# A change to a kernel

A Trainium2 kernel in raw Bass. Each change is traced through the code before it is run; then its result is given, and at the end why.

## The inputs

From the reference program:

~~~python
D_MODEL = 1024
BATCH = 1
SEQ = 1024
DEPTH = 1
N_MEM = 256
EPS = 1e-5
NEG_INF = -1e30
H_A = 8
HD_A = 64
D_A = H_A * HD_A
WIN_DIL = ((128, 1), (512, 4), (2048, 16))
BLK = 128
D_B = D_MODEL - D_A
S5_CH = 16
S5_G = D_B // S5_CH
S5_P = 64
D_IN = 3 * D_A + D_B
NUM_BUCKETS = 32
REL_MAX_DIST = 2048
H_X = 4
HD_X = 128
D_X = H_X * HD_X
N_EXPERTS = 32
TOP_K = 4
D_FF = D_MODEL
SWIGLU_ALPHA = 1.702
SWIGLU_LIMIT = 7.0
MOE_BLOCK = 128
kernel_name = "hybrid_dilated_s5_moe_trunk"
_drawn_inputs = setup_inputs
def setup_inputs(seed: int = 0) -> dict:
    key = jax.random.key(seed)
    ks = iter(jax.random.split(key, 40))
    def nrm(shape, scale):
        return scale * jax.random.normal(next(ks), shape, jnp.float32)
    def gain(shape):
        return 1.0 + nrm(shape, 0.01)
    L = DEPTH
    n_idx = jnp.arange(S5_P, dtype=jnp.float32)
    return {
        "x": nrm((BATCH, SEQ, D_MODEL), 1.0),
        "mem": nrm((BATCH, N_MEM, D_MODEL), 1.0),
        "rel_bias": nrm((NUM_BUCKETS, H_A), 0.2),
        "norm_mix": gain((L, D_MODEL)),
        "w_in": nrm((L, D_MODEL, D_IN), D_MODEL ** -0.5),
        "s5_a_re": -0.5 + nrm((L, S5_G, S5_P), 0.01),
        "s5_a_im": math.pi * n_idx + nrm((L, S5_G, S5_P), 0.01),
        "s5_b_re": nrm((L, S5_G, S5_P, S5_CH), (2 * S5_CH) ** -0.5),
        "s5_b_im": nrm((L, S5_G, S5_P, S5_CH), (2 * S5_CH) ** -0.5),
        "s5_c_re": nrm((L, S5_G, S5_CH, S5_P), (2 * S5_P) ** -0.5),
        "s5_c_im": nrm((L, S5_G, S5_CH, S5_P), (2 * S5_P) ** -0.5),
        "s5_log_dt": jax.random.uniform(next(ks), (L, S5_G), jnp.float32,
                                        math.log(1e-3), math.log(1e-1)),
        "s5_d": nrm((L, D_B), 1.0),
        "w_glu": nrm((L, D_B, D_B), D_B ** -0.5),
        "b_glu": nrm((L, D_B), 0.01),
        "g_out_attn": gain((L, D_A)),
        "g_out_ssm": gain((L, D_B)),
        "w_out": nrm((L, D_MODEL, D_MODEL), D_MODEL ** -0.5),
        "norm_xattn": gain((L, D_MODEL)),
        "norm_mem": gain((L, D_MODEL)),
        "w_xq": nrm((L, D_MODEL, D_X), D_MODEL ** -0.5),
        "w_xkv": nrm((L, D_MODEL, 2 * D_X), D_MODEL ** -0.5),
        "w_xo": nrm((L, D_X, D_MODEL), D_X ** -0.5),
        "norm_moe": gain((L, D_MODEL)),
        "w_router": nrm((L, D_MODEL, N_EXPERTS), D_MODEL ** -0.5),
        "b_router": nrm((L, N_EXPERTS), 0.01),
        "w1": nrm((L, N_EXPERTS, D_MODEL, 2 * D_FF), D_MODEL ** -0.5),
        "b1": nrm((L, N_EXPERTS, 2 * D_FF), 0.01),
        "w2": nrm((L, N_EXPERTS, D_FF, D_MODEL), D_FF ** -0.5),
        "b2": nrm((L, N_EXPERTS, D_MODEL), 0.01),
        "norm_final": gain((D_MODEL,)),
    }
def setup_inputs(seed=0):
    import zlib
    import numpy as np
    out = dict(_drawn_inputs(seed))
    spreads = {}
    factors = {'s5_a_re': 64.0,
     'b_glu': 5.786,
     'g_out_attn': 3.736,
     'g_out_ssm': 3.739,
     'norm_xattn': 8.0,
     'norm_mem': 8.0,
     'b1': 64.0,
     'b2': 64.0,
     'norm_final': 30.762,
     'norm_moe': 8.0,
     'b_router': 8.0}
    for name, (base, spread) in spreads.items():
        noise = np.random.default_rng([zlib.crc32(name.encode()), seed]).standard_normal(out[name].shape)
        drawn = base * np.exp(spread * noise) if base else spread * noise
        out[name] = __import__('jax').numpy.asarray(drawn.astype(out[name].dtype))
    for name, factor in factors.items():
        out[name] = (out[name] * factor).astype(out[name].dtype)
    return out
~~~

## The kernel

This version passes the check below. Parts that the changes do not touch are left out, as marked.

~~~python
import math
from collections import namedtuple
from contextlib import ExitStack
import numpy as np
# ... lines 5 to 11 stand in the diff
ALU = mybir.AluOpType
AX = mybir.AxisListType
P = 128
D = 1024
S = 1024
NB = S // P
KC = D // P
EPS = 1e-5
NEG = -1e30
H_A, HD_A = 8, 64
D_A = H_A * HD_A
WIN_DIL = ((128, 1), (512, 4), (2048, 16))
NUM_BUCKETS, REL_MAX = 32, 2048
D_B = D - D_A
MB = D_B // P
CH = 16
G = D_B // CH
ST = 64
T = 8
J = S // T
N_MEM, H_X, HD_X = 256, 4, 128
E, TOPK, F = 32, 4, 1024
LIMIT, ALPHA = 7.0, 1.702
# ... lines 35 to 42 stand in the diff
ONEHOT_ROWS = NUM_BUCKETS + 1
def shape_constants():
    dist = S - 1 - np.arange(LINE)
    n = np.maximum(dist, 0)
    exact = NUM_BUCKETS // 2
    nf = np.maximum(n, 1).astype(np.float32)
    scale = np.float32(math.log(REL_MAX / exact))
    large = exact + (np.log(nf / np.float32(exact)) / scale * np.float32(NUM_BUCKETS - exact)).astype(np.int32)
    bucket = np.where(n < exact, n, np.minimum(large, NUM_BUCKETS - 1))
    held = sum(((dist % d == 0) & (dist >= 0) & (dist <= w)).astype(np.float64) for w, d in WIN_DIL)
    table = np.zeros((ONEHOT_ROWS, LINE), np.float32)
    table[bucket, np.arange(LINE)] = 1.0
    table[NUM_BUCKETS] = np.where(held > 0, np.log(np.maximum(held, 1)), NEG)
    return table
class Chain:
    def __init__(self, eng, sem):
        self.eng, self.sem, self.n = eng, sem, 0
    def step(self, ins):
        self.n += 1
        ins.then_inc(self.sem, 1)
        return self.n
    def link(self, ins):
        self.eng.wait_ge(self.sem, self.step(ins))
def memory(nc, ctx):
    m = {}
    def at(name, kib, shape, dt=F32):
        t = nc.alloc_sbuf_tensor_at(name, shape, dt, offset=BASE + int(kib * KB))
        m[name] = t
        return t
# ... lines 72 to 89 left out
    small("g_moe", [P, KC])
# ... lines 91 to 156 left out
    at("oT", 187, [P, H_X, S])
    at("junkd", 203, [P, D])
    at("wr", 112, [P, KC, E])
    at("br", 113.5, [1, E])
    at("logit", 152.5, [P, NB, E])
    at("top8", 154, [P, NB, 8])
    at("idx8", 154.5, [P, NB, 8], U32)
    at("idxf", 155, [P, NB, 8])
    at("gates", 155.5, [P, NB, 8])
    at("gsum", 156, [P, 2, NB])
    at("m4", 156.25, [P, NB, TOPK, E])
    at("maskE", 160.5, [P, NB, E])
    at("rank", 161.5, [P, NB, E])
    at("pref", 162.5, [P, NB + 1, E])
    at("tri", 164, [P, P])
    at("iota_e", 164.5, [P, E])
    at("iota_w", 165, [P, WIN])
    at("dest", 166, [P, 4, NB * TOPK])
    at("desti", 166.75, [P, 2, NB * TOPK], I32)
    at("tok1", 167.25, [P, NB])
    at("dumpid", 167.5, [P, WIN])
    at("lo", 187, [P, 4, P])
# ... lines 179 to 192 stand in the diff
    at("idx_g", 171, [P, WIN], I32)
# ... lines 194 to 200 stand in the diff
    at("glu", 198, [P, 2, 2, WIN])
    at("lin", 202, [P, 2, 2, WIN])
    at("fin", 0, [P, NB, D])
    at("fout", 80, [P, NB, D])
    at("gfin", 112, [P, D])
    at("jf", 116, [P, D])
    m["ps"] = ctx.enter_context(nc.psum_tensor("ps", [P, 8, 512], F32))
    return namedtuple("Memory", m)(**m)
def chunked(w, cols):
    return w[:, cols].rearrange("(k p) n -> p k n", p=P)
def root(nc, m, ch, col, width, n=1):
    cols = slice(col, col + n)
    ch.link(nc.gpsimd.tensor_scalar(m.ss[:, cols], m.ss[:, cols], width * EPS, None, ALU.add))
    ch.link(nc.gpsimd.tensor_tensor(m.rs[:, cols], m.ss[:, cols], m.half[:, 0:1].to_broadcast([P, n]), ALU.pow))
    return nc.gpsimd.tensor_scalar(m.rs[:, cols], m.rs[:, cols], math.sqrt(width), None, ALU.mult)
def phase_a(nc, block, m, a, sem):
    x_in = [sem(f"x_in{b}") for b in range(NB)]
    mem_in, par_in, c_in, b_in, gain_in, bn_in = (sem(n) for n in ("mem_in", "par_in", "c_in", "b_in", "gain_in", "bn_in"))
    w_in = [sem(f"wa_in{i}") for i in range(6)]
    ident_ok, squared, rooted, scaled, transposed = (sem(n) for n in ("ident_ok", "squared", "rooted", "scaled", "transposed"))
    tr_act, tr_dve, pj_act, pj_dve, grouped = (sem(n) for n in ("tr_act", "tr_dve", "pj_act", "pj_dve", "grouped"))
    u_out, lam_ok, lam_act, s5_step, act_step, prep_ok = (sem(n) for n in ("u_out", "lam_ok", "lam_act", "s5_step", "act_step", "prep_ok"))
    lam_inv = sem("lam_inv")
    units = [(a.w_in, slice(3 * D_A, 4 * D_A)), (a.w_in, slice(D_A, 2 * D_A)), (a.w_in, slice(2 * D_A, 3 * D_A)),
             (a.w_in, slice(0, D_A)), (a.w_xkv, slice(0, 512)), (a.w_xkv, slice(512, 1024))]
    PRM, CRE, B1G, B2G, MEMG = 16, 17, 19, 20, 21
    @block.sync
    def _(sp):
        sp.dma_start(m.xrow[:, 0], a.x[0:P]).then_inc(x_in[0], 16)
        for b in range(1, NB):
            sp.dma_start(m.xrow[:, b], a.x[b * P:(b + 1) * P]).then_inc(x_in[b], 16)
            if b in (3, 7):
                n = b // 4
                sp.dma_start(m.wa0[:] if n == 0 else m.wa1[:], chunked(*units[n])).then_inc(w_in[n], 16)
        sp.wait_ge(transposed, 16)
        sp.dma_start(m.memrow[:], a.mem.rearrange("(b p) d -> p b d", p=P)).then_inc(mem_in, 16)
        for n in range(2, 6):
            sp.wait_ge(grouped, 8 * (n - 1))
            sp.dma_start((m.wa0 if n % 2 == 0 else m.wa1)[:], chunked(*units[n])).then_inc(w_in[n], 16)
# ... lines 240 to 244 left out
    def tr_evac(j, out_scale):
        bank = m.ps[:, j % 4, :]
# ... lines 247 to 249 left out
        if j == PRM:
            return m.prm[:, :, :], m.ps[:, j % 4, 0:P].rearrange("p (q g) -> p q g", g=G), None
# ... lines 252 to 255 left out
        if j == B2G:
            return m.b2T[:, :], m.ps[:, j % 4, 0:256], None
        k = j - MEMG
        return m.memT[:, k, :], m.ps[:, j % 4, 0:N_MEM], m.g_mem[:, k:k + 1]
    def proj_dst(i):
        bank = m.ps[:, 4 + i % 4, :]
# ... lines 262 to 273 left out
        if i < 36:
            return m.kmT[:, i - 32, :], m.ps[:, 4 + i % 4, 0:N_MEM], 1.0
        return m.vm[:, i - 36, :], bank, 1.0
    @block.scalar
    def _(act):
        for dst, src in ((m.g_mix, a.norm_mix), (m.g_x, a.norm_xattn), (m.g_mem, a.norm_mem), (m.g_moe, a.norm_moe),
                         (m.g_oa, a.g_out_attn), (m.g_ob, a.g_out_ssm), (m.bglu, a.b_glu)):
            act.dma_start(dst[:], src.rearrange("(k p) -> p k", p=P)).then_inc(gain_in, 16)
# ... lines 282 to 284 left out
        for r, src in enumerate((a.s5_c_re, a.s5_c_im)):
            for dup in range(2):
                act.dma_start(m.Cn[:, :, r, dup * ST:(dup + 1) * ST],
                              src.rearrange("g c p -> (g c) p").rearrange("(i q) p -> q i p", i=4)).then_inc(c_in, 16)
        for r, src in enumerate((a.s5_b_re, a.s5_b_im)):
            for dup in range(2):
                act.dma_start(m.Bri[dup * ST:(dup + 1) * ST, r], src.rearrange("g p c -> p g c")).then_inc(b_in, 16)
# ... lines 292 to 300 left out
        def evac_tr(j):
            act.wait_ge(transposed, j + 1)
            dst, src, g = tr_evac(j, None)
            nc.scalar.activation(dst, src, ACT.Copy if g is None else ACT.Identity, **({} if g is None else {"scale": g})).then_inc(tr_act, 1)
        def evac_pj(i):
# ... lines 306 to 308 left out
            dst, src, s = proj_dst(i)
            nc.scalar.activation(dst, src, ACT.Copy, scale=s).then_inc(pj_act, 1)
# ... lines 311 to 335 left out
    def _(dve):
# ... lines 337 to 339 left out
        def evac_tr(j):
            dve.wait_ge(transposed, j + 1)
            dst, src, g = tr_evac(j, None)
            if g is None:
                nc.vector.tensor_copy(dst, src).then_inc(tr_dve, 1)
            else:
                nc.vector.tensor_scalar(dst, src, g, None, ALU.mult).then_inc(tr_dve, 1)
        def evac_pj(i):
# ... lines 348 to 350 left out
            dst, src, s = proj_dst(i)
            nc.vector.tensor_scalar(dst, src, s, None, ALU.mult).then_inc(pj_dve, 1)
# ... lines 353 to 373 left out
    def _(pe):
# ... lines 375 to 378 left out
        def put(j, sources, width=P):
            free_bank(j)
            for i, src in enumerate(sources):
                rows = src.shape[0]
                last = nc.tensor.transpose(m.ps[:, j % 4, i * width:i * width + rows], src, m.ident[0:rows, 0:rows])
            last.then_inc(transposed, 1)
# ... lines 385 to 397 left out
        def project(weights, moving, width):
# ... lines 399 to 401 left out
            for k in range(KC):
                last = nc.tensor.matmul(m.ps[:, 4 + i % 4, 0:width], weights(k), moving(k), start=(k == 0), stop=(k == KC - 1))
            group[0] += 1
            return last.then_inc(grouped, 1)
        pe.wait_ge(tr_act, 8)
        pe.wait_ge(tr_dve, 8)
        for n in range(4):
            w = m.wa0 if n % 2 == 0 else m.wa1
            pe.wait_ge(w_in[n], 16)
# ... lines 411 to 423 left out
        pe.wait_ge(w_in[4], 16)
        for c in range(H_X):
            project(lambda k: m.wa0[:, k, c * P:(c + 1) * P], lambda k: m.memT[:, k, :], N_MEM)
        pe.wait_ge(w_in[5], 16)
# ... lines 428 to 430 left out
    def _(pool):
        nc.gpsimd.memset(m.ident[:], 0.0).then_inc(ident_ok, 1)
        pool.wait_ge(ident_ok, 1)
        nc.gpsimd.affine_select(out=m.ident[:], in_=m.ident[:], compare_op=ALU.not_equal, fill=1.0, base=0,
# ... lines 435 to 447 left out
        pool.sem_inc(lam_ok, 1)
# ... lines 449 to 454 left out
        ch.link(ts(lam[:, 10, :], lam[:, 10, :], MAGIC, None, ALU.subtract))
        src = lam[:, 4, :]
        for c in (c1, c2, c3):
            ch.link(ts(lam[:, 11, :], lam[:, 10, :], c, None, ALU.mult))
            ch.link(tt(lam[:, 6, :], src, lam[:, 11, :], ALU.subtract))
            src = lam[:, 6, :]
# ... lines 461 to 466 left out
        pool.sem_inc(lam_ok, 1)
# ... lines 468 to 474 left out
        pool.sem_inc(lam_ok, 1)
# ... lines 476 to 482 left out
        ch.link(tt(lam[:, 7, :], lam[:, 7, :], lam[:, 8, :], ALU.subtract))
# ... lines 484 to 488 left out
        pool.sem_inc(prep_ok, 1)
# ... lines 490 to 496 left out
        for n in range(1, T):
# ... lines 498 to 500 left out
            ch.link(tt(Pw[:, n + 1, 0, :], t0, t1, ALU.subtract))
# ... lines 502 to 504 left out
        up, dn = slice(0, ST), slice(ST, P)
        for dst, half, part, sign in ((F12[up, 0], up, 0, 1.0), (F12[dn, 0], dn, 1, -1.0), (F12[up, 1], up, 1, -1.0),
                                      (F12[dn, 1], dn, 0, -1.0)):
            ch.link(ts(dst, Pw[half, :, part, :], sign, None, ALU.mult))
        for dst, half, part, sign in ((G12[up, 0], up, 0, 1.0), (G12[dn, 0], dn, 1, 1.0), (G12[up, 1], up, 1, -1.0),
                                      (G12[dn, 1], dn, 0, 1.0)):
            ch.link(ts(dst, Pw[half, 0:T, part, :], sign, None, ALU.mult))
# ... lines 512 to 522 left out
        ch.link(tt(m.bb[:, 0], s0, s1, ALU.subtract))
# ... lines 524 to 541 left out
def phase_b(nc, block, m, a, sem):
# ... lines 543 to 547 left out
    def copied(eng, i):
        eng.wait_ge(b_dve if evac_by[i] == "dve" else b_act, evac_by[:i + 1].count(evac_by[i]))
# ... lines 550 to 565 left out
    def evac(eng, engine, i):
        eng.wait_ge(bst, i + 1)
        bank = m.ps[:, i % 6, :].rearrange("p (g n) -> p g n", g=4)
        done = b_act if evac_by[i] == "act" else b_dve
        copy = (lambda dst, src: nc.scalar.activation(dst, src, ACT.Copy)) if evac_by[i] == "act" else nc.vector.tensor_copy
# ... lines 571 to 576 left out
        elif i < Y0:
            if i < V0 + 2:
                eng.wait_ge(k_out, 16)
                eng.wait_ge(pad_out, 16)
            r, q = divmod(i - V0, 8)
            copy(m.V[:, 1:J + 1, r, 4 * q:4 * q + 4], bank.rearrange("p g j -> p j g")).then_inc(done, 1)
        else:
            if i == Y0:
                eng.wait_ge(b_act, evac_by.count("act"))
            for n in range(4):
                g = 4 * (i - Y0) + n
                last = nc.vector.scalar_tensor_tensor(out=m.Y1[:, g, :], in0=m.U[:, g, :], scalar=m.dskip[:, g:g + 1],
                                                      in1=bank[:, n, :], op0=ALU.mult, op1=ALU.add)
            last.then_inc(done, 1)
# ... lines 591 to 602 left out
    def _(dve):
        for n in range(3):
            dve.wait_ge(line_mm, n + 1)
            nc.vector.tensor_copy(m.line[:, n * 384:(n + 1) * 384], m.ps[0:H_A, 6 + n % 2, 0:384]).then_inc(line_ok, 1)
# ... lines 607 to 611 left out
    def _(pe):
        def group(i, emit):
            if i >= 6:
                copied(pe, i - 6)
            for n in range(4):
                last = emit(n, m.ps[:, i % 6, n * P:(n + 1) * P])
            last.then_inc(bst, 1)
        pe.wait_ge(oh_in, 32)
        pe.wait_ge(ones_row, 1)
        for n in range(3):
            if n == 2:
                pe.wait_ge(line_ok, 1)
            nc.tensor.matmul(m.ps[0:H_A, 6 + n % 2, 0:384], m.rb[:], m.ohb[:, n * 384:(n + 1) * 384],
# ... lines 625 to 646 left out
def phase_c(nc, block, m, a, sem):
    bias_in = [sem(f"bias_in{h}") for h in range(H_A)]
    scored, maxed, exped, probs_t, probs_copied, valued, normed, c_step, scan_step = (
        sem(n) for n in ("scored", "maxed", "exped", "probs_t", "probs_copied", "valued", "normed", "c_step", "scan_step"))
# ... lines 651 to 653 left out
    before = [sum(halves[:i]) for i in range(N + 1)]
    @block.sync
    def _(sp):
        for h in range(H_A):
            src = bass.AP(a.skew_dram.tensor, h * P * (LINE + 1) + P - 1, [[LINE, P], [1, S]])
            sp.dma_start(m.bias[:, h, :], src).then_inc(bias_in[h], 16)
    @block.tensor
    def _(pe):
        def scores(i):
# ... lines 663 to 665 left out
            rows = slice(HD_A * (h % 2), HD_A * (h % 2) + HD_A)
            keys = P * (q + 1)
            for lo in range(0, keys, 512):
                n = min(512, keys - lo)
                last = nc.tensor.matmul(m.ps[:, 2 * (i % 2) + lo // 512, 0:n], m.qT[rows, h // 2, q * P:(q + 1) * P],
                                        m.kT[rows, h // 2, lo:lo + n], start=True, stop=True)
            last.then_inc(scored, 1)
        scores(0)
        for i, (h, q) in enumerate(tiles):
# ... lines 675 to 677 left out
            for n in range(halves[i]):
# ... lines 679 to 681 left out
                for kb in range(4 * n, min(4 * n + 4, q + 1)):
                    last = nc.tensor.transpose(m.ps[:, 4 + g % 2, (kb % 4) * P:(kb % 4 + 1) * P],
                                               m.pr[:, i % 2, kb * P:(kb + 1) * P], m.ident[:])
                last.then_inc(probs_t, 1)
            if i >= 2:
                pe.wait_ge(normed, i - 1)
            for n in range(halves[i]):
                g = before[i] + n
                pe.wait_ge(probs_copied, g + 1)
                for kb in range(4 * n, min(4 * n + 4, q + 1)):
                    last = nc.tensor.matmul(m.ps[:, 6 + i % 2, 0:HD_A], m.prT[:, g % 2, (kb % 4) * P:(kb % 4 + 1) * P],
                                            m.v[:, kb, h * HD_A:(h + 1) * HD_A], start=(kb == 0), stop=(kb == q))
            last.then_inc(valued, 1)
    @block.vector
    def _(dve):
        ch = Chain(dve, c_step)
        def normalise(i):
# ... lines 699 to 702 left out
            nc.vector.tensor_scalar(m.ya[:, q, h * HD_A:(h + 1) * HD_A], m.ps[:, 6 + i % 2, 0:HD_A], den, None,
                                    ALU.mult).then_inc(normed, 1)
        for i, (h, q) in enumerate(tiles):
# ... lines 706 to 712 left out
            flat = m.ps[:, 2 * (i % 2):2 * (i % 2) + 2, :].rearrange("p b n -> p (b n)")
            ch.link(nc.vector.tensor_tensor_reduce(out=m.sc[:, i % 2, 0:keys], in0=flat[:, 0:keys],
                                                   in1=m.bias[:, h, P * (NB - 1 - q):S], scale=1.0, scalar=-3.0e38,
# ... lines 716 to 721 left out
    def _(act):
        for i, (h, q) in enumerate(tiles):
# ... lines 724 to 731 left out
            for n in range(halves[i]):
# ... lines 733 to 738 left out
                cols = P * min(4, q + 1 - 4 * n)
                nc.scalar.activation(m.prT[:, g % 2, 0:cols], m.ps[:, 4 + g % 2, 0:cols], ACT.Copy).then_inc(probs_copied, 1)
# ... lines 741 to 756 left out
def phase_d(nc, block, m, a, sem):
# ... lines 758 to 761 left out
        sem(n) for n in ("gelued", "sq_a", "sq_b", "sq_h", "rooted_d", "step_pool", "step_dve", "step_act"))
    gated, scaled_b, h_ready, xn_ready, maxed_x, exped_x, px_ready, y_added = (
        sem(n) for n in ("gated", "scaled_b", "h_ready", "xn_ready", "maxed_x", "exped_x", "px_ready", "y_added"))
    groups, at = [], {}
    def plan(name, count, by):
        at[name] = len(groups)
        groups.extend(by if isinstance(by, list) else [by] * count)
    both = ["act", "dve"]
# ... lines 770 to 784 left out
    def bank(i):
        return m.ps[:, i % 8, :]
    def copied(eng, i):
        eng.wait_ge(d_dve if groups[i] == "dve" else d_act, groups[:i + 1].count(groups[i]))
    def scaled_copy(who, i, dst, src, g):
        if who == "act":
            nc.scalar.activation(dst, src, ACT.Identity, scale=g).then_inc(d_act, 1)
        else:
            nc.vector.tensor_scalar(dst, src, g, None, ALU.mult).then_inc(d_dve, 1)
    def spread_copy(who, eng, name, i):
# ... lines 795 to 797 left out
        eng.wait_ge(filled, n + 1)
# ... lines 799 to 810 left out
    def _(sp):
        sp.dma_start(m.h[:], a.x.rearrange("(b p) d -> p b d", p=P)).then_inc(h_in, 16)
        for n in range(2):
            sp.dma_start((m.wd1, m.wd2)[n][:], chunked(a.w_out, slice(512 * n, 512 * n + 512))).then_inc(wout_in[n], 16)
# ... lines 815 to 821 left out
        sp.dma_start(m.wd0[:], chunked(a.w_xq, slice(0, 512))).then_inc(wxq_in, 16)
# ... lines 823 to 826 left out
    def _(pe):
        count = [0]
        def group(emit):
            i = count[0]
# ... lines 831 to 833 left out
            count[0] += 1
        def product(weights, moving, width, kc):
            def emit(out):
                for k in range(kc):
                    last = nc.tensor.matmul(out[:, 0:width], weights(k), moving(k), start=(k == 0), stop=(k == kc - 1))
                return last
            group(emit)
        def transposes(sources):
            def emit(out):
                for n, src in enumerate(sources):
                    last = nc.tensor.transpose(out[:, n * P:(n + 1) * P], src, m.ident[:])
                return last
            group(emit)
        def emit_y(q):
            def emit(out):
                for n in range(4):
                    last = nc.tensor.matmul(out[:, n * P:(n + 1) * P], m.Cp[:, 4 * q + n, CH:CH + P], m.V[:, 0:J, 0, 4 * q + n],
                                            start=True, stop=True)
                return last
# ... lines 853 to 862 left out
        for b in range(NB):
            for n in range(2):
                product(lambda k: m.yaT[:, k, b * P:(b + 1) * P], lambda k: (m.wd1, m.wd2)[n][:, k, :], 512, 4)
# ... lines 866 to 868 left out
        for c in range(MB):
            for half in range(2):
                product(lambda k: m.wd0[:, k, c * P:(c + 1) * P], lambda k: yflat[:, k, half * 512:(half + 1) * 512], 512, MB)
        pe.wait_ge(sq_b, MB)
        def emit_ss(out):
            for b in range(NB):
                for c in range(MB):
                    last = nc.tensor.matmul(out[:, b:b + 1], m.sq[:, c, b * P:(b + 1) * P], m.ones[:, 0:1], start=(c == 0), stop=(c == MB - 1))
            return last
        group(emit_ss)
        pe.wait_ge(scaled_b, MB)
        for b in range(NB):
            for n in range(2):
                product(lambda k: m.ybT[:, k, b * P:(b + 1) * P], lambda k: (m.wd1, m.wd2)[n][:, 4 + k, :], 512, 4)
# ... lines 883 to 889 left out
        for c in range(H_X):
            for half in range(2):
                product(lambda k: m.wd0[:, k, c * P:(c + 1) * P], lambda k: m.hT[:, k, half * 512:(half + 1) * 512], 512, KC)
        copied(pe, at["XQ"] + 6)
        copied(pe, at["XQ"] + 7)
        for blk in range(9):
            if blk < 8:
                hd, half = blocks[blk]
                for n in range(4):
                    q = 4 * half + n
                    product(lambda k: m.qxT[:, hd, q * P:(q + 1) * P], lambda k: m.kmT[:, hd, :], N_MEM, 1)
            if blk:
# ... lines 902 to 907 left out
                product(lambda k: m.vm[:, k, hd * P:(hd + 1) * P], lambda k: m.pxT[:, k, :], 512, 2)
# ... lines 909 to 911 left out
        for b in range(NB):
            for n in range(2):
                product(lambda k: m.oT[:, k, b * P:(b + 1) * P], lambda k: wxo[:, k, n * 512:(n + 1) * 512], 512, H_X)
    @block.vector
    def _(dve):
# ... lines 917 to 924 left out
        def add_to_h(name, i, col):
# ... lines 926 to 928 left out
            if col is None:
# ... lines 930 to 999 left out
    def _(act):
# ... lines 1001 to 1009 left out
        act.sem_inc(sq_a, 1)
        copied(act, at["YA"] + 7)
        for i in range(8):
            c, half = divmod(i, 2)
            act.wait_ge(filled, at["GL"] + i + 1)
            nc.scalar.activation(m.gate_s[:, c, half * 512:(half + 1) * 512], bank(at["GL"] + i), ACT.Sigmoid,
# ... lines 1016 to 1019 left out
        for b in range(NB):
            copied(act, at["PB"] + 2 * b + 1)
            ch.link(nc.scalar.activation(m.junkd[:], m.h[:, b], ACT.Square, accum_out=m.ss[:, b:b + 1]))
            act.sem_inc(sq_h, 1)
# ... lines 1024 to 1027 left out
        def exps(blk):
            for n in range(4):
# ... lines 1030 to 1033 left out
                ch.link(nc.scalar.activation(m.px[:, i % 8, :], bank(at[("S", blk)] + n)[:, 0:N_MEM], ACT.Exp, scale=scale_x,
                                             bias=m.negx[:, i % 8:i % 8 + 1], accum_out=m.denx[:, i % 8:i % 8 + 1]))
                act.sem_inc(exped_x, 1)
                act.sem_inc(d_act, 1)
# ... lines 1038 to 1056 left out
def phase_e(nc, block, m, a, sem):
# ... lines 1058 to 1063 left out
    def copied(eng, i):
        if i < HT + 16:
            eng.wait_ge(e_act if i % 2 == 0 else e_dve, i // 2 + 1)
        else:
            eng.wait_ge(e_dve, 8 + i - LG + 1)
    def bank(i):
        return m.ps[:, i % 8, :]
    @block.sync
    def _(sp):
        sp.dma_start(a.acc_dram[0:S].rearrange("(b p) d -> p b d", p=P), m.h[:]).then_inc(acc_out, 16)
        sp.dma_start(a.acc_dram[S:S + WIN].rearrange("(b p) d -> p b d", p=P), m.h[:, 0:WIN // P]).then_inc(acc_out, 16)
# ... lines 1075 to 1080 left out
    def _(act):
# ... lines 1082 to 1084 left out
        for b in range(NB):
            ch.link(nc.scalar.activation(m.junkd[:], m.h[:, b], ACT.Square, accum_out=m.ss[:, b:b + 1]))
            act.sem_inc(sq3, 1)
        for i in range(0, 16, 2):
            half, k = divmod(i, 8)
            act.wait_ge(filled, i + 1)
            nc.scalar.activation(m.hT[:, k, half * 512:(half + 1) * 512], bank(i), ACT.Identity, scale=m.g_moe[:, k:k + 1]).then_inc(e_act, 1)
# ... lines 1092 to 1094 left out
    def _(pe):
        for half in range(2):
            pe.wait_ge(xn3, 4 * (half + 1))
            for k in range(KC):
# ... lines 1099 to 1101 left out
                for n in range(4):
                    last = nc.tensor.transpose(bank(i)[:, n * P:(n + 1) * P], (m.xn, m.xnb)[half][:, n, k * P:(k + 1) * P], m.ident[:])
                last.then_inc(filled, 1)
# ... lines 1105 to 1107 left out
        for b in range(NB):
# ... lines 1109 to 1111 left out
            last = nc.tensor.matmul(out, m.ones[0:1, :], m.br[:], start=False, stop=True)
        last.then_inc(filled, 1)
# ... lines 1114 to 1123 left out
    def _(dve):
# ... lines 1125 to 1130 left out
        for i in range(1, 16, 2):
            half, k = divmod(i, 8)
            dve.wait_ge(filled, i + 1)
            v.tensor_scalar(m.hT[:, k, half * 512:(half + 1) * 512], bank(i), m.g_moe[:, k:k + 1], None, ALU.mult).then_inc(e_dve, 1)
# ... lines 1135 to 1137 left out
        for b in range(NB):
            last = v.max(m.top8[:, b, :], m.logit[:, b, :])
            ch.step(last)
# ... lines 1141 to 1143 left out
        v.tensor_tensor(m.gates[:, :, 0:TOPK], m.top8[:, :, 0:TOPK], m.top8[:, :, 0:1].to_broadcast([P, NB, TOPK]),
                        ALU.subtract).then_inc(diffed, 1)
# ... lines 1146 to 1166 left out
        dve.sem_inc(e_dve, 2)
# ... lines 1168 to 1176 left out
        ch.link(v.tensor_tensor(rk, rk, lof, ALU.subtract))
# ... lines 1178 to 1199 left out
    def _(pool):
        ch = Chain(pool, step_pool)
        g = nc.gpsimd
        g.memset(m.tri[:], 1.0).then_inc(consts, 1)
        g.iota(m.iota_e[:], [[1, E]], base=0, channel_multiplier=0, allow_small_or_imprecise_dtypes=True)
        g.iota(m.iota_w[:], [[1, WIN]], base=0, channel_multiplier=0, allow_small_or_imprecise_dtypes=True).then_inc(consts, 1)
        g.iota(m.tok1[:], [[P, NB]], base=1, channel_multiplier=1, allow_small_or_imprecise_dtypes=True)
        g.iota(m.dumpid[:], [[0, WIN // 2], [P, 2]], base=DUMP + 1, channel_multiplier=1, allow_small_or_imprecise_dtypes=True).then_inc(consts, 1)
        pool.wait_ge(consts, 1)
        g.affine_select(out=m.tri[:], in_=m.tri[:], compare_op=ALU.is_gt, fill=0.0, base=0, pattern=[[1, P]],
                        channel_multiplier=-1).then_inc(consts, 1)
        for b in range(NB):
            pool.wait_ge(sq3, b + 1)
            root(nc, m, ch, b, D).then_inc(root3, 1)
def each_task(eng, m, name, body):
    done, count = eng.alloc_register(f"tasks_{name}"), eng.alloc_register(f"count_{name}")
    eng.reg_mov(done, 0)
    with eng.Fori(0, E) as e:
        eng.reg_load(count, m.cnt_i[0:1, bass.ds(e, 1)])
        with eng.Fori(0, NWIN) as w:
            left = eng.snap(eng.snap(count, min_val=0, max_val=S) - w * WIN)
            with eng.If(left > 0):
                body(e, w, eng.snap(done, min_val=0, max_val=E * NWIN), left)
                eng.reg_add(done, done, 1)
    return done
# ... lines 1225 to 1245 stand in the diff
        with eng.If(left > P):
            body(WIN)
    @block.sync
    def _(sp):
        def body(e, w, n, left):
            for s in range(SLOTS):
                if s < L1S:
                    lo = F * (s % 2) + WIN * (s // 2)
                    src = a.w1[bass.ds(e, 1), :, lo:lo + WIN]
                    sp.wait_ge(l1_full, n * JF + 2 * (s // 2) + 2)
                else:
                    lo = WIN * (s - L1S)
                    src = a.w2[bass.ds(e, 1), :, lo:lo + WIN]
                    sp.wait_ge(l2_full, n * KC + 2 * (s - L1S) + 2)
                sp.dma_start(m.we[s][:], src.rearrange("o (k p) n -> p (o k) n", p=P)).then_inc(w_in[s], 16)
        each_task(sp, m, "sp", body)
    @block.gpsimd
    def _(pool):
        g = nc.gpsimd
        for buf in (m.xg0, m.xg1, m.outT):
            g.memset(buf[:], 0.0).then_inc(init_f, 1)
        g.iota(m.sx[:], [[P, 2]], base=DUMP, channel_multiplier=1).then_inc(init_f, 1)
        pool.wait_ge(init_f, 4)
        pool.sem_inc(rows_out, 1)
        before, gathers1, scatters1 = (pool.alloc_register(r) for r in ("left_before", "gathers1", "scatters1"))
        for r in (before, gathers1, scatters1):
            pool.reg_mov(r, 0)
        xg, orow = (m.xg0, m.xg1), (m.orow0, m.orow1)
        last_row, last_token = pool.to_reg(S + WIN - 1), pool.to_reg(S - 1)
        def value(r, top):
            return pool.snap(r, min_val=0, max_val=top)
# ... lines 1277 to 1283 stand in the diff
            with pool.If(value(before, S) > P):
# ... lines 1285 to 1292 stand in the diff
            pool.indirect_dma_start(xg[half][:], None, a.xn_dram, bass.IndirectOffsetOnAxis(m.gx[:, half:half + 1], 0),
                                    bounds_check=last_token, oob_is_err=False).then_inc(gathered[half], 16)
        def body(e, w, n, left):
            pool.wait_ge(x_full, n * 4 + 1)
            g.tensor_copy(m.gx[:], m.idx_g[:, bass.ds(e * 8 + w * 2, 2)]).then_inc(idx_step, 1)
            pool.wait_ge(idx_step, n * 2 + 1)
            pool.sem_inc(pool_seen, 1)
            gather(0)
            with pool.If(left > P):
                gather(1)
                pool.wait_ge(gathered[1], value(gathers1, E * NWIN) * 16 + 16)
# ... lines 1304 to 1312 stand in the diff
        done = each_task(pool, m, "pool", body)
        scatter_last(pool.snap(done, min_val=0, max_val=E * NWIN))
    @block.tensor
    def _(pe):
        pe.sem_inc(l1_full, JF)
        pe.sem_inc(l2_full, KC)
        pe.sem_inc(x_full, 1)
        pe.wait_ge(init_f, 4)
# ... lines 1321 to 1344 stand in the diff
            pe.wait_ge(o_ready, n * 4 + 1)
            count = parts(width)
# ... lines 1347 to 1353 stand in the diff
                        last = nc.tensor.transpose(m.ps[:, q % 2, width * i + P * half:width * i + P * half + P], (m.xg0, m.xg1)[half][:, k * P:(k + 1) * P], m.ident[:])
                last.then_inc(x_full, 4 // count)
        def transposes_out(n, width):
            pe.wait_ge(biased, n * KC + KC)
            count = parts(width)
            for o in range(count):
                half, q = divmod(o, 2)
                if o >= 2:
                    pe.wait_ge(o_ready, n * 4 + o)
                for i in range(4):
                    last = nc.tensor.transpose(m.ps[:, o % 2, P * i:P * i + P], m.outT[:, 4 * q + i, half * P:half * P + P], m.ident[:])
# ... lines 1365 to 1395 stand in the diff
        n = pe.snap(done, min_val=0, max_val=E * NWIN)
        by_width(pe, pe.snap(before, min_val=0, max_val=S), lambda width: transposes_out(n, width))
    @block.vector
    def _(dve):
# ... lines 1400 to 1406 stand in the diff
            if i == 0:
                dve.wait_ge(acted, n * 4 + j // 2 + 1)
            dve.wait_ge(l1_full, n * JF + JF + j + 1)
# ... lines 1410 to 1444 stand in the diff
        def body(e, w, n, left):
            by_width(dve, left, lambda C: body_of(e, n, C))
        dve.wait_ge(init_f, 4)
        lin_bias = m.b1T[:].rearrange("p (e h j) -> p e h j", h=2, j=JF)[:, :, 1, :]
        v.tensor_scalar(lin_bias, lin_bias, 1.0, None, ALU.add).then_inc(psum_init, 1)
        dve.wait_ge(psum_init, 2)
        each_task(dve, m, "dve", body)
    @block.scalar
    def _(act):
        act.sem_inc(o_ready, 1)
        before, column = act.alloc_register("before_act"), act.alloc_register("column_act")
        act.reg_mov(before, 0)
# ... lines 1457 to 1470 stand in the diff
            count = parts(width)
            act.wait_ge(rows_out, n + 1)
            for o in range(count):
                half, q = divmod(o, 2)
                act.wait_ge(o_full, n * 4 + (o + 1) * (4 // count))
                act.sem_inc(act_seen, 1)
                nc.scalar.activation((m.orow0, m.orow1)[half][:, q * 512:(q + 1) * 512], m.ps[:, o % 2, :], ACT.Identity,
# ... lines 1478 to 1502 stand in the diff
            act.reg_mov(column, e * 8 + w * 2)
        done = each_task(act, m, "act", body)
        n = act.snap(done, min_val=0, max_val=E * NWIN)
        by_width(act, act.snap(before, min_val=0, max_val=S), lambda width: rows_of(n, width, warm=False))
def phase_g(nc, block, m, a, sem):
    f_in, f_out, g_in = [sem(f"f_in{b}") for b in range(NB)], sem("f_out"), sem("g_in")
    sq_f, root_f, fin_ok, step_g, act_g = (sem(n) for n in ("sq_f", "root_f", "fin_ok", "step_g", "act_g"))
    @block.sync
    def _(sp):
        for b in range(NB):
            sp.dma_start(m.fin[:, b], a.acc_dram[b * P:(b + 1) * P]).then_inc(f_in[b], 16)
        for b in range(NB):
            sp.wait_ge(fin_ok, b + 1)
            sp.dma_start(a.out[0, b * P:(b + 1) * P], m.fout[:, b]).then_inc(f_out, 16)
        sp.wait_ge(f_out, 16 * NB)
    @block.scalar
    def _(act):
        ch = Chain(act, act_g)
        act.dma_start(m.gfin[:], a.norm_final.rearrange("(a n) -> a n", a=1).to_broadcast([P, D])).then_inc(g_in, 16)
        for b in range(NB):
            act.wait_ge(f_in[b], 16)
            ch.link(nc.scalar.activation(m.jf[:], m.fin[:, b], ACT.Square, accum_out=m.ss[:, b:b + 1]))
            act.sem_inc(sq_f, 1)
# ... lines 1526 to 1538 left out
_SCRATCH = {"u_dram": (D_B, S), "kp_dram": (CH, G, 240), "line_dram": (H_A, LINE), "skew_dram": (H_A, P, LINE + 1), "y_dram": (G, CH, T, J),
            "xn_dram": (S, D), "acc_dram": (S + WIN, D)}
# ... lines 1541 to 1548 left out
            def sem(name):
                held.append(nc.alloc_semaphore(name=name))
                return held[-1]
# ... lines 1552 to 1556 left out
_STACKED = ("norm_mix", "w_in", "s5_a_re", "s5_a_im", "s5_b_re", "s5_b_im", "s5_c_re", "s5_c_im", "s5_log_dt", "s5_d",
# ... lines 1558 to 1560 left out
def kernel(**inputs):
# ... lines 1562 to 1567 left out
    for name in _INS:
        arr = _np.ascontiguousarray(inputs[name])
        arrays[f"in_{name}"] = arr
        ap = nc.dram_tensor(f"in_{name}", arr.shape, _mybir.dt.from_np(arr.dtype), kind="ExternalInput").ap()
        aps[name] = ap[0] if name in _STACKED else ap
    arrays["in_onehot"] = shape_constants()
    aps["onehot"] = nc.dram_tensor("in_onehot", (ONEHOT_ROWS, LINE), F32, kind="ExternalInput").ap()
    aps["out"] = nc.dram_tensor("out_0", (1, S, D), F32, kind="ExternalOutput").ap()
# ... lines 1576 to 1578 left out
~~~

## The check

Each version is built for the chip and then run in the instruction-level simulator with its race detector on. The run must end, and the outputs must be finite and agree with the reference within bounds. A version can fail by a data race, a semaphore race, a deadlock, NaN or inf, wrong values, a read of memory that it has not written, or a refusal by the build. The simulator fills memory that was never written with NaN and refuses most reads of bytes that still belong to an earlier tile.

## Change 1, to the kernel above

~~~diff
--- before.py
+++ after.py
@@ -5,7 +5,6 @@
 import concourse.bass as bass
 from concourse import mybir
 F32 = mybir.dt.float32
-F32R = mybir.dt.float32r
 I32 = mybir.dt.int32
 U32 = mybir.dt.uint32
 ACT = mybir.ActivationFunctionType
@@ -35,8 +34,8 @@
 LINE = 1152
 WIN = 256
 NWIN = S // WIN
-WIDTHS = (64, 96, 128, 160, 192, 224, 256)
-L1S, SLOTS, HIGHS = 8, 12, 4
+WIDTHS = (128, 160, 192, 224, 256)
+L1S, SLOTS = 8, 12
 DUMP = S
 KB = 1024
 BASE = 16640
@@ -179,14 +178,11 @@
     at("hi", 189, [P, 4, 2, WIN])
     places = [8 * i if i < 6 else 64 + 8 * (i - 6) for i in range(SLOTS)]
     m["we"] = [at(f"we{i}", kib, [P, KC, WIN]) for i, kib in enumerate(places)]
-    m["wl"] = [at(f"wl{i}", kib, [P, KC, WIN], F32R) for i, kib in enumerate(places)]
-    m["wh"] = [at(f"wh{i}", 112 + 8 * i, [P, KC, WIN], F32R) for i in range(HIGHS)]
     at("xg0", 48, [P, D])
     at("xg1", 52, [P, D])
-    at("xTh", 144, [P, KC, WIN], F32R)
-    at("xTl", 152, [P, KC, WIN], F32R)
-    at("acth", 160, [P, KC, WIN], F32R)
-    at("sg", 168, [P, 2, WIN])
+    at("xT", 112, [P, KC, WIN])
+    at("act", 120, [P, KC, WIN])
+    at("sg", 160, [P, 2, 2, WIN])
     at("gx", 170, [P, 2], I32)
     at("sx", 170.25, [P, 2], I32)
     at("list_f", 174, [P, 2, WIN])
@@ -194,7 +190,6 @@
     at("idx_s", 172, [P, WIN], I32)
     at("gate_l", 173, [P, WIN])
     at("list_t", 176, [P, 2, WIN])
-    at("actl", 174, [P, KC, WIN], F32R)
     at("outT", 182, [P, KC, WIN])
     at("orow0", 190, [P, D])
     at("orow1", 194, [P, D])
@@ -1225,21 +1220,14 @@
 def phase_f(nc, block, m, a, sem):
     w_in = [sem(f"we_in{s}") for s in range(SLOTS)]
     gathered, scattered = [sem("gathered0"), sem("gathered1")], [sem("scattered0"), sem("scattered1")]
-    x_full, xh_ok, xl_ok, l1_full, glu_ok, lin_ok, swished, acted = (
-        sem(n) for n in ("x_full", "xh_ok", "xl_ok", "l1_full", "glu_ok", "lin_ok", "swished", "acted"))
-    hi_ok, lo_dve, lo_pool = sem("hi_ok"), sem("lo_dve"), sem("lo_pool")
+    x_full, xt_act, xt_dve, l1_full, glu_ok, lin_ok, swished, acted = (
+        sem(n) for n in ("x_full", "xt_act", "xt_dve", "l1_full", "glu_ok", "lin_ok", "swished", "acted"))
     l2_full, biased, o_full, o_ready, step_f, init_f, idx_step = (
         sem(n) for n in ("l2_full", "biased", "o_full", "o_ready", "step_f", "init_f", "idx_step"))
     psum_init, rows_in, rows_out, pool_seen, act_seen, warmed = (sem(n) for n in ("psum_init", "rows_in", "rows_out", "pool_seen", "act_seen", "warmed"))
     JF = F // P
-    POOL_LO = (0, 1, 5, 10)
-    DVE_LO = tuple(s for s in range(SLOTS) if s not in POOL_LO)
-    H_SUB = ALU.subtract
     def parts(width):
         return 2 * (width // P)
-    def low(eng, vec, n, s, sem_lo):
-        eng.wait_ge(hi_ok, n * SLOTS + s + 1)
-        vec.tensor_tensor(m.wl[s][:], m.we[s][:], m.wh[s % HIGHS][:].bitcast(F32), H_SUB).then_inc(sem_lo, 1)
     def by_width(eng, left, body):
         with eng.If(left < P + 1):
             body(P)
@@ -1277,7 +1265,7 @@
         def scatter(half):
             pool.indirect_dma_start(a.acc_dram, bass.IndirectOffsetOnAxis(m.sx[:, half:half + 1], 0), orow[half][:], None,
                                     bounds_check=last_row, oob_is_err=True, compute_op=ALU.add).then_inc(scattered[half], 16)
-        def scatter_last(n, between=None):
+        def scatter_last(n):
             pool.wait_ge(o_ready, n * 4 + 5)
             pool.sem_inc(pool_seen, 1)
             scatter(0)
@@ -1285,8 +1273,6 @@
                 scatter(1)
                 pool.wait_ge(scattered[1], value(scatters1, E * NWIN) * 16 + 16)
                 pool.reg_add(scatters1, scatters1, 1)
-            if between:
-                between()
             pool.wait_ge(scattered[0], n * 16 + 16)
             pool.sem_inc(rows_out, 1)
         def gather(half):
@@ -1304,9 +1290,7 @@
                 pool.reg_add(gathers1, gathers1, 1)
             pool.wait_ge(gathered[0], n * 16 + 16)
             pool.sem_inc(rows_in, 1)
-            for s in POOL_LO[:-1]:
-                low(pool, g, n, s, lo_pool)
-            scatter_last(n, between=lambda: low(pool, g, n, POOL_LO[-1], lo_pool))
+            scatter_last(n)
             g.tensor_copy(m.sx[:], m.idx_s[:, bass.ds(e * 8 + w * 2, 2)]).then_inc(idx_step, 1)
             pool.reg_mov(before, left)
             pool.wait_ge(idx_step, n * 2 + 2)
@@ -1321,24 +1305,11 @@
         pe.wait_ge(psum_init, 1)
         before = pe.alloc_register("before_pe")
         pe.reg_mov(before, 0)
-        def wait_high(n, s):
-            pe.wait_ge(hi_ok, n * SLOTS + s + 1)
-        def wait_low(n, s):
-            if s in POOL_LO:
-                pe.wait_ge(lo_pool, n * len(POOL_LO) + POOL_LO.index(s) + 1)
-            else:
-                pe.wait_ge(lo_dve, n * len(DVE_LO) + DVE_LO.index(s) + 1)
-        def three(out, n, s, j, high, lowp, ks, W, start, stop, fresh):
-            cols = slice((j % 2) * P, (j % 2 + 1) * P)
-            if fresh:
-                wait_high(n, s)
+        def product(out, n, s, j, moving, ks, W):
+            if j % 2 == 0 and ks[0] == 0:
+                pe.wait_ge(w_in[s], n * 16 + 16)
             for k in ks:
-                for mov in (high, lowp):
-                    nc.tensor.matmul(out, m.wh[s % HIGHS][:, k, cols], mov[:, k, 0:W], start=start and k == ks[0] and mov is high, stop=False)
-            if fresh:
-                wait_low(n, s)
-            for k in ks:
-                last = nc.tensor.matmul(out, m.wl[s][:, k, cols], high[:, k, 0:W], start=False, stop=stop and k == ks[-1])
+                last = nc.tensor.matmul(out, m.we[s][:, k, (j % 2) * P:(j % 2 + 1) * P], moving[:, k, 0:W], start=(k == 0), stop=(k == KC - 1))
             return last
         def transposes_in(n, width):
             pe.wait_ge(rows_in, n + 1)
@@ -1347,7 +1318,7 @@
             per = KC // count
             for q in range(count):
                 if q >= 2:
-                    pe.wait_ge(xl_ok, n * KC + per * (q - 1))
+                    pe.wait_ge((xt_act, xt_dve)[q % 2], n * 4 + 2)
                 for i in range(per):
                     for half in range(width // P):
                         k = per * q + i
@@ -1365,31 +1336,32 @@
                 last.then_inc(o_full, 4 // count)
         def task(n, W):
             transposes_in(n, P if W <= P else WIN)
-            pe.wait_ge(xl_ok, n * KC + KC)
+            pe.wait_ge(xt_act, n * 4 + 4)
+            pe.wait_ge(xt_dve, n * 4 + 4)
             for j in range(JF):
                 bank = m.ps[:, 2 + j % 3, :]
                 if j >= 3:
                     pe.wait_ge(lin_ok, n * JF + j - 2)
                 for part in range(2):
-                    last = three(bank[:, part * WIN:part * WIN + W], n, 2 * (j // 2) + part, j, m.xTh, m.xTl, list(range(KC)), W, True, True, j % 2 == 0)
+                    last = product(bank[:, part * WIN:part * WIN + W], n, 2 * (j // 2) + part, j, m.xT, range(KC), W)
                 last.then_inc(l1_full, 1)
             by_width(pe, pe.snap(before, min_val=0, max_val=S), lambda width: transposes_out(n, width))
-            early, late = list(range(JF - 2)), [JF - 2, JF - 1]
+            early, late = range(JF - 2), range(JF - 2, JF)
             pe.wait_ge(acted, n * 4 + 5)
             for j in range(2):
-                three(m.ps[:, 5 + j, 0:W], n, L1S, j, m.acth, m.actl, early, W, True, False, j == 0)
+                product(m.ps[:, 5 + j, 0:W], n, L1S, j, m.act, early, W)
             pe.wait_ge(acted, n * 4 + 6)
             for j in range(2):
-                three(m.ps[:, 5 + j, 0:W], n, L1S, j, m.acth, m.actl, late, W, False, True, False).then_inc(l2_full, 1)
+                product(m.ps[:, 5 + j, 0:W], n, L1S, j, m.act, late, W).then_inc(l2_full, 1)
             for j in range(2, KC):
                 if j >= 3:
                     pe.wait_ge(biased, n * KC + KC + j - 2)
-                three(m.ps[:, 5 + j % 3, 0:W], n, L1S + j // 2, j, m.acth, m.actl, list(range(JF)), W, True, True, j % 2 == 0).then_inc(l2_full, 1)
+                product(m.ps[:, 5 + j % 3, 0:W], n, L1S + j // 2, j, m.act, range(JF), W).then_inc(l2_full, 1)
         def body(e, w, n, left):
             kind = pe.snap((left + (S - 1)) >> 5) - S // 32
             for W in WIDTHS:
                 at = W // 32 - 1
-                with (pe.If(kind < 2) if W == WIDTHS[0] else pe.If(kind > at - 1) if W == WIN else pe.If(kind == at)):
+                with (pe.If(kind < WIDTHS[0] // 32) if W == WIDTHS[0] else pe.If(kind > at - 1) if W == WIN else pe.If(kind == at)):
                     task(n, W)
             pe.reg_mov(before, left)
         done = each_task(pe, m, "pe", body)
@@ -1400,7 +1372,6 @@
         v = nc.vector
         v.memset(m.ps[:, 2:8, :], 0.0).then_inc(psum_init, 1)
         dve.sem_inc(biased, KC)
-        dve.sem_inc(step_f, 1)
         dve.sem_inc(acted, 2)
         def front(e, n, j, C):
             bank, b, i = m.ps[:, 2 + j % 3, :], (j // 2) % 2, j % 2
@@ -1410,35 +1381,27 @@
             v.tensor_scalar(m.glu[:, b, i, 0:C], bank[:, 0:C], m.b1T[:, bass.ds(e * 16 + j, 1)], LIMIT, ALU.add, ALU.min).then_inc(glu_ok, 1)
             v.tensor_scalar(m.lin[:, b, i, 0:C], bank[:, WIN:WIN + C], m.b1T[:, bass.ds(e * 16 + JF + j, 1)], LIMIT + 1, ALU.add, ALU.min).then_inc(lin_ok, 1)
         def back(n, p, C):
-            b, js, base = p % 2, slice(2 * p, 2 * p + 2), n * 12 + 3 * p + 1
-            sg, glu, lin = m.sg[:, :, 0:C], m.glu[:, b, :, 0:C], m.lin[:, b, :, 0:C]
+            b, js = p % 2, slice(2 * p, 2 * p + 2)
+            sg, glu, lin = m.sg[:, b, :, 0:C], m.glu[:, b, :, 0:C], m.lin[:, b, :, 0:C]
             dve.wait_ge(swished, n * 4 + p + 1)
             v.tensor_tensor(sg, sg, glu, ALU.mult).then_inc(step_f, 1)
-            dve.wait_ge(step_f, base + 1)
+            dve.wait_ge(step_f, n * 4 + p + 1)
             dve.wait_ge(lin_ok, n * JF + 2 * p + 2)
-            v.scalar_tensor_tensor(out=m.acth[:, js, 0:C], in0=lin, scalar=1.0 - LIMIT, in1=sg, op0=ALU.max, op1=ALU.mult).then_inc(step_f, 1)
-            v.scalar_tensor_tensor(out=lin, in0=lin, scalar=1.0 - LIMIT, in1=sg, op0=ALU.max, op1=ALU.mult).then_inc(step_f, 1)
-            dve.wait_ge(step_f, base + 3)
-            v.tensor_tensor(m.actl[:, js, 0:C], lin, m.acth[:, js, 0:C].bitcast(F32), H_SUB).then_inc(acted, 1)
+            v.scalar_tensor_tensor(out=m.act[:, js, 0:C], in0=lin, scalar=1.0 - LIMIT, in1=sg, op0=ALU.max, op1=ALU.mult).then_inc(acted, 1)
         def body_of(e, n, C):
-            per = KC // parts(C)
-            for k in range(KC):
-                dve.wait_ge(xh_ok, n * KC + per * (k // per) + per)
-                src = m.ps[:, (k // per) % 2, C * (k % per):C * (k % per) + C]
-                v.scalar_tensor_tensor(out=m.xTl[:, k, 0:C], in0=src, scalar=m.g_moe[:, k:k + 1], in1=m.xTh[:, k, 0:C].bitcast(F32),
-                                       op0=ALU.mult, op1=H_SUB).then_inc(xl_ok, 1)
+            count = parts(C)
+            per = KC // count
+            for q in range(1, count, 2):
+                dve.wait_ge(x_full, n * 4 + 1 + (q + 1) * (4 // count))
+                for i in range(per):
+                    k = per * q + i
+                    v.tensor_scalar(m.xT[:, k, 0:C], m.ps[:, 1, C * i:C * i + C], m.g_moe[:, k:k + 1], None, ALU.mult).then_inc(xt_dve, 1)
             for p in range(4):
-                for i in range(2):
-                    front(e, n, 2 * p + i, C)
-                    if i == 1 and p == 3:
-                        back(n, p, C)
-                    if 2 * p + 2 + i in DVE_LO:
-                        low(dve, v, n, 2 * p + 2 + i, lo_dve)
-                    if i == 0 and p:
-                        back(n, p - 1, C)
-            for s in (10, 11):
-                if s in DVE_LO:
-                    low(dve, v, n, s, lo_dve)
+                front(e, n, 2 * p, C)
+                if p:
+                    back(n, p - 1, C)
+                front(e, n, 2 * p + 1, C)
+            back(n, 3, C)
             for j in range(KC):
                 dve.wait_ge(l2_full, n * KC + KC + j + 1)
                 v.tensor_scalar(m.outT[:, j, 0:C], m.ps[:, 5 + j % 3, 0:C], m.b2T[:, bass.ds(e * KC + j, 1)], None, ALU.add).then_inc(biased, 1)
@@ -1457,14 +1420,7 @@
         act.reg_mov(column, 0)
         def table(n, i):
             nc.scalar.activation(m.warm[:], m.half[:], ACT.Sigmoid).then_inc(warmed, 1)
-            act.wait_ge(warmed, n * 3 + i + 1)
-        def high(n, s):
-            act.wait_ge(w_in[s], n * 16 + 16)
-            if s < HIGHS:
-                act.wait_ge(l2_full, n * KC + 2 * s + 2)
-            else:
-                act.wait_ge(l1_full, n * JF + JF + 2 * ((s - HIGHS) // 2) + 2)
-            nc.scalar.activation(m.wh[s % HIGHS][:], m.we[s][:], ACT.Identity).then_inc(hi_ok, 1)
+            act.wait_ge(warmed, n * 2 + i + 1)
         def rows_of(n, width, warm=True):
             if warm:
                 table(n, 1)
@@ -1478,25 +1434,18 @@
                                      scale=m.gate_l[:, bass.ds(act.snap(column, min_val=0, max_val=WIN - 2) + half, 1)]).then_inc(o_ready, 4 // count)
         def body_of(e, n, C):
             table(n, 0)
-            high(n, 0)
-            high(n, 1)
             count = parts(C)
             per = KC // count
-            for k in range(KC):
-                if k % per == 0:
-                    act.wait_ge(x_full, n * 4 + 1 + (k // per + 1) * (4 // count))
-                nc.scalar.activation(m.xTh[:, k, 0:C], m.ps[:, (k // per) % 2, C * (k % per):C * (k % per) + C], ACT.Identity,
-                                     scale=m.g_moe[:, k:k + 1]).then_inc(xh_ok, 1)
+            for q in range(0, count, 2):
+                act.wait_ge(x_full, n * 4 + 1 + (q + 1) * (4 // count))
+                for i in range(per):
+                    k = per * q + i
+                    nc.scalar.activation(m.xT[:, k, 0:C], m.ps[:, 0, C * i:C * i + C], ACT.Identity, scale=m.g_moe[:, k:k + 1]).then_inc(xt_act, 1)
             for p in range(4):
-                high(n, 2 * p + 2)
-                high(n, 2 * p + 3)
                 act.wait_ge(glu_ok, n * JF + 2 * p + 2)
-                act.wait_ge(step_f, n * 12 + 3 * p + 1)
-                nc.scalar.activation(m.sg[:, :, 0:C], m.glu[:, p % 2, :, 0:C], ACT.Sigmoid, scale=ALPHA).then_inc(swished, 1)
+                act.wait_ge(acted, n * 4 + p + 1)
+                nc.scalar.activation(m.sg[:, p % 2, :, 0:C], m.glu[:, p % 2, :, 0:C], ACT.Sigmoid, scale=ALPHA).then_inc(swished, 1)
             by_width(act, act.snap(before, min_val=0, max_val=S), lambda width: rows_of(n, width))
-            table(n, 2)
-            high(n, 10)
-            high(n, 11)
         def body(e, w, n, left):
             by_width(act, left, lambda C: body_of(e, n, C))
             act.reg_mov(before, left)
~~~

### Trace

1. Hunks in order.
 - Constants: `F32R` and `HIGHS` go; `WIDTHS` starts at 128.
 - Memory: `wl`, `wh`, `xTh`, `xTl`, `acth`, `actl` go. `xT` sits at 112, `act` at 120, and `sg` at 160 with shape [P,2,2,WIN].
 - Semaphores: `xh_ok`, `xl_ok`, `hi_ok`, `lo_dve`, `lo_pool` go; `xt_act` and `xt_dve` come in. `low` goes.
 - Pool: the `low` calls and the `between` argument go.
 - PE: `three` becomes `product`, reading `m.we[s]` behind `w_in[s]`. Banks 0 and 1 are released by `xt_act`/`xt_dve`.
 - DVE: `back` has two instructions, the `step_f` seed goes, and DVE evacuates bank 1.
 - ACT: `high` goes, ACT evacuates bank 0, `table` counts by 2, and `sg` is double-buffered.

2. Space. `xT` and `act` are 8*256*4 = 8 KiB each, so 112-120 and 120-128, inside the old `wh` range 112-144. `sg` is 2*2*256*4 = 4 KiB, 160-164, inside old `acth` 160-168. Phase F already overwrote all of it, so nothing that it still needs lives there. `we` takes 0-48 and 64-112, `xg0`/`xg1` 48-56. No overlap arises.

3. Do the removed names leave a reader behind? Phase F is wholly printed, between the listing and the diff, and has no remaining use of `wl`, `wh`, `hi_ok`, `H_SUB` or `low`. Whether a left-out line of an earlier phase uses `F32R`, or already places a buffer named `xT`, cannot be seen; no printed line does.

4. Weights. sp loads `m.we[s]` after `l1_full >= n*JF + 2*(s//2) + 2`. `l1_full` starts at 8, so n=0 passes at once. For n=1, s=6 the value is 16: the seed 8 plus all eight j of task 0, including j=7, the last reader of slots 6 and 7. For s=11 the `l2_full` value at n=1 is 8+6+2 = 16, again after j=7. Direct PE reads of `we` are therefore covered on the overwrite side.

5. Is every first read of a slot behind its load? `product` waits when `j % 2 == 0 and ks[0] == 0`. Layer 1 j=0 waits for slots 0 and 1 through `part`; j=6 waits for 6 and 7. Layer 2 j=0 waits for slot 8 in the `early` call; j=1 and both `late` calls follow it on PE; j=2, 4, 6 wait for 9, 10, 11. The value `n*16+16` is one DMA per task, and the next DMA cannot issue until PE finishes with the slot. No other increments can satisfy the wait.

6. Accumulation flags. `start=(k == 0)` and `stop=(k == KC - 1)`: in layer 2, j=0 opens bank 5 over k=0..5 and j=1 opens bank 6, then k=6,7 close each. The Trainium skill's PSUM page says a `first_mm` clears bits over its whole bank and quadrants; the two open groups are in different banks. In layer 1 the two parts share a bank, but part 0 is complete before part 1 starts, and cleared bits do not alter data. Operands are F32 in SBUF with F32 PSUM output, and a stationary slice has 128 columns.

7. Bank 0/1 evacuation, C=128: `count`=2, `per`=4. PE adds 2 to `x_full` per q. ACT at q=0 waits `n*4+3`; DVE at q=1 waits `n*4+5`. From seed 1 those are the first and second groups. Each engine increments its own semaphore four times.
 C=256: `count`=4, `per`=2. ACT waits +2 and +4 over `n*4` (q=0, 2: 1+1, 1+3); DVE waits +3 and +5. PE at q=2 waits `xt_act >= n*4+2`, meaning both reads of bank 0 are finished; at q=3, `xt_dve >= n*4+2`. Final values are `n*4+4` on both.

8. Could ACT and DVE meet PE in one bank? ACT reads `m.ps[:, 0, ...]` and DVE `m.ps[:, 1, ...]`, and step 7 holds PE's refill. Old-row transposes in banks 0/1 follow L1, so they follow both `n*4+4` waits. The next task's `transposes_in` waits `o_ready >= n*4+1`: seed 1 plus four per earlier `rows_of`. Closed.

9. Overwriting `xT` while task n's L1 still reads it: ACT passes `glu_ok >= n*JF+8`, which needs `front` j=7, which waits `l1_full >= n*JF+JF+8`. DVE makes that wait itself. Both are past all L1 reads. `act` is rewritten only after DVE's own `l2_full >= n*KC+KC+8` of the preceding task.

10. `acted`: seed 2, plus one per `back`. PE's `n*4+5` means backs 0..2, so k=0..5 exist for `early`; `n*4+6` means back 3. ACT's `acted >= n*4+p+1` before writing `sg[p%2]` means back p-2 is done: at p=2 the value 3 is back 0, the last user of `sg[0]`. At p=0 of task 1 the value 5 is back 2 of task 0, also on half 0. The same numbers protect `glu` and `lin` in `front`.

11. `step_f` lost its seed. Does the count still match? Only the `tensor_tensor` in `back` increments it: 4 per task, waited as `n*4+p+1`. First trip 1, p=3 of task 0 gives 4, p=0 of task 1 gives 5. It separates the in-place write of `sg` from the next DVE read. The skill's VectorE page warns that DRAIN does not make a same-engine read-after-write safe; this semaphore does. `lin_ok >= n*JF+2*p+2` covers `lin`, and `swished` covers `glu` through ACT's `glu_ok` wait.

12. Deadlock test. DVE order is front 0, front 1, front 2, back 0, front 3, front 4, back 1, front 5, front 6, back 2, front 7, back 3. Front 4 needs `acted` 3 (back 0, already issued); front 6 needs 4 (back 1). Back 0 needs sigmoid 0, which needs fronts 0 and 1. PE j=3 needs `lin_ok` 1. Bank 1 evacuation precedes the fronts and needs only PE. No cycle.

13. ACT afterwards enters `rows_of`, which waits `rows_out` and `o_full`. PE reaches `transposes_out` after L1, waiting `biased >= n*KC+KC`, seed or prior task. For four parts its `o_ready` waits are fed by ACT, already past its sigmoids. Pool waits `o_ready >= n*4+5`, produced there. `table` runs twice per task, matching `warmed >= n*2+i+1`; the last `rows_of` has `warm=False`.

14. Pool's removed `low` calls carried only `hi_ok` waits and `lo_pool` increments, all gone together. `scatter_last` still waits both scatters before `rows_out`. The index copies keep their `idx_step` waits.

15. Width selection. `left`=128 gives 1151>>5 = 35, minus 32 = 3, under 128//32 = 4, so W=128. `left`=129 gives 4, matching W=160 with `at`=4. `left`=225 gives 7, greater than 6, so W=256. The lower widths merge into 128 and no kind is unmatched. For W=160, DVE reads columns to 256: the `m.ps[:, 2:8, :]` memset or older matmul data, written and finite. L2 uses `0:W` only.

16. Bank reuse across tasks: L1 j=0 follows PE's earlier `acted` wait, beyond front 7. L2 j=0..2 follow `biased >= n*KC+KC`, so banks 5-7 are drained; j=3 waits `+1`. Closed.

17. Values: plain F32 products replace a three-term split of the same product, with bias, clamps and gate unchanged, so precision should not fall.

18. Weighing: no failure was found. The riskiest new access is DVE's read of PSUM bank 1 beside ACT's bank 0 while PE refills; `pe.wait_ge((xt_act, xt_dve)[q % 2], n * 4 + 2)` closes it. The remaining risk is an unseen name or use from step 3. The forecast is a pass.

Verdict before the run: it passes the check (chance of passing: 91 in 100).

### Result

The version failed with a data race.

~~~text
PsumBankConflict: PSUM bank conflict (core 0): PE WRITE(ps) and the earlier Activation READ(ps) both use PSUM bank 0, partitions 0-31, and nothing orders them: the earlier instruction is Activation instruction #788 and engine PE is only synchronized with Activation instructions through #786.
Prior Instruction I-9918 : ACT Activation out=[dt.float32@orow0_177_set:[[1024, 128], [1, 512]]] in=[dt.float32@ps_set:[[4096, 128], [1, 512]], 0, dt.float32@gate_l_174_set:R[Activation_tmp_9916][[256, 128], [1, 1]], 0] func=ActivationFunctionType.Identity  update:S[o_ready]+=2
Current Instruction I-9229 :  PE Matmult wait:S[biased]>=R[PE_tmp_9226] out=[dt.float32@ps_set:[[4096, 128], [1, 128]]] in=[dt.float32@ident_55_set:[[128, 128], [1, 128]], dt.float32@outT_176_set:[[2048, 128], [1, 128]]] start_tensor_calc=True stop_tensor_calc=True is_transpose=True tile_size=(128, 128) tile_position=(0, 0) 
~~~

## Trying a fix

The message pairs Activation #788, a `rows_of` read of bank 0 into `orow0` (`o_ready` += 2, so two parts), with a PE transpose of `outT` that waited only on `biased`. PE knows ACT only through #786. That fits the body's order: sigmoid 3, warm-up from `table(n, 1)`, then this read. Inside a task, `transposes_in` waits `o_ready >= n*4+1`, covering all earlier `rows_of` calls. The last `transposes_out`, behind `each_task`, has no such call before it. In the old kernel ACT ran `high(n, 10)` and `high(n, 11)` after `rows_of`, and PE waited for their `hi_ok`; removing these dropped the order. Step 8 checked only the next task. The repair must order PE's tail after the last in-task `rows_of`; its count is seed 1 plus 4 per task. The tail alone lacks it.

~~~diff
--- before.py
+++ after.py
@@ -1367,4 +1367,5 @@
         done = each_task(pe, m, "pe", body)
         n = pe.snap(done, min_val=0, max_val=E * NWIN)
+        pe.wait_ge(o_ready, n * 4 + 1)
         by_width(pe, pe.snap(before, min_val=0, max_val=S), lambda width: transposes_out(n, width))
     @block.vector
~~~

With N tasks done, `o_ready` is 4N+1 exactly when the last in-task `rows_of` has read banks 0 and 1, so both are free. That `rows_of` needs only the in-task transposes and `rows_out`, so no cycle arises; with N = 0 the seed suffices. The final `rows_of` increments later, behind `o_full`. No space changes. Other orders that `hi_ok` carried were recounted and hold; a fault hidden behind the first remains the main risk. Chance of passing: 93 in 100.

The patched version passed the check.

The run confirms that the added wait removes the conflict and that the check finds no further fault behind it; the patched version was not run on a chip. It cures the fault: PE's tail now follows ACT's reads of both banks. The wait asks a little more than bank 0 alone needs, since it also holds bank 0's refill until ACT has read bank 1 for the last time. No other printed place needs the wait.

## Why change 1 failed

A PSUM bank needs an order between its last reader on one engine and its next writer on another, on every path to that writer. By the Trainium skill's PSUM page, TensorE writing and ScalarE reading one bank and quadrant together is a hardware error without arbitration. The hazard is real on a chip; whether layer 2 usually hides it was not run.

Before the change, PE's `wait_high` for slots 10 and 11 in layer 2 supplied that order without naming the banks; `w_in[s]`, which replaced it, says nothing about ACT.

The trace in hindsight. Step 8 went wrong. It closed the row transposes with "The next task's `transposes_in` waits `o_ready >= n*4+1`", assuming that every later use of banks 0 and 1 lies in another task. The printed lines after `each_task` call `transposes_out` once more, without `transposes_in`; its first wait is `biased`, and its own `o_ready` wait applies only for `o >= 2`.

Step 13 mentioned ACT's last `rows_of` with `warm=False` but did not follow PE's matching tail. Step 16 checked bank reuse for banks 2 to 7 only, so it did not come back to banks 0 and 1.

Step 3 treated the removal of `hi_ok` as a matter of leftover names. Listing what each removed wait ordered would have exposed the lost edge. Step 18 thus named the wrong access as the riskiest.

To carry over. When a change removes a cross-engine semaphore, list every earlier instruction that its wait also ordered, and trace the code after the task loop separately, because it skips the waits at the start of the loop body.
